# A change to a kernel

A Trainium2 kernel in raw Bass. Each change is traced through the code before it is run; then its result is given, and at the end why.

## The inputs

From the reference program:

~~~python
D_MODEL = 1024
BATCH = 1
SEQ = 512
DEPTH = 1
CHUNK = 64
N_META = 16
BLOCK = 128
N_MIXERS = 3
POOL_WINDOWS = (2, 4, 8, 16)
N_POOL_GROUPS = len(POOL_WINDOWS)
POOL_GROUP = D_MODEL // N_POOL_GROUPS
SWA_HEAD_DIM = 64
SWA_Q_HEADS = D_MODEL // SWA_HEAD_DIM
SWA_KV_HEADS = 2
SWA_WINDOW = 128
SWA_WINDOW_CHUNKS = SWA_WINDOW // CHUNK
DIFF_HEAD_DIM = 64
DIFF_HEADS = D_MODEL // (2 * DIFF_HEAD_DIM)
DIFF_EPS = 1e-5
N_EXPERTS = 32
TOP_K = 4
D_EXPERT = D_MODEL
SWIGLU_ALPHA = 1.702
SWIGLU_LIMIT = 7.0
MOE_BLOCK = 128
DEEPNORM_ALPHA = (2 * DEPTH) ** 0.25
DEEPNORM_BETA = (8 * DEPTH) ** -0.25
LN_EPS = 1e-5
N_POOL_LAYERS = len(range(0, DEPTH, N_MIXERS))
N_SWA_LAYERS = len(range(1, DEPTH, N_MIXERS))
N_DIFF_LAYERS = len(range(2, DEPTH, N_MIXERS))
kernel_name = "hybrid_pool_swa_diff_moe_trunk"
F32 = jnp.float32
~~~

The reference program's inputs, by name, type and shape:

~~~text
x: float32 [1, 512, 1024]
meta_tokens: float32 [16, 1024]
pool_w: float32 [1, 4, 256, 256]
pool_scale: float32 [1, 1024]
swa_wqkv: float32 [0, 1024, 1280]
swa_bqkv: float32 [0, 1280]
swa_wo: float32 [0, 1024, 1024]
swa_bo: float32 [0, 1024]
swa_sinks: float32 [0, 16]
diff_wqkv: float32 [0, 1024, 3072]
diff_wo: float32 [0, 1024, 1024]
diff_lambda: float32 [0, 4, 64]
diff_subln_g: float32 [0, 128]
router_w: float32 [1, 32, 1024]
router_b: float32 [1, 32]
moe_wgu: float32 [1, 32, 1024, 2048]
moe_bgu: float32 [1, 32, 2048]
moe_wd: float32 [1, 32, 1024, 1024]
moe_bd: float32 [1, 32, 1024]
ln_g: float32 [1, 2, 1024]
ln_b: float32 [1, 2, 1024]
~~~

## The kernel

This version passes the check below. Parts that the changes do not touch are left out, as marked.

~~~python
from contextlib import ExitStack
import numpy as np
import concourse.bass as bass
from concourse import mybir
P = 128
SEQ, D, META = 512, 1024, 16
NT = SEQ // P
KD = D // P
WINDOWS = (2, 4, 8, 16)
NG = len(WINDOWS)
GW = D // NG
E, TOPK, F = 32, 4, 1024
BANK = 512
NB = 3
ALPHA = 2.0 ** 0.25
LN_EPS = 1e-5
LIMIT, SWISH = 7.0, 1.702
EP = E + 1
BQ = 2 * F // 4
# ... lines 20 to 53 stand in the diff
            return ctx.enter_context(nc.sbuf_tensor(name, shape, dt))
        def sem(name):
            return ctx.enter_context(nc.semaphore(name))
        h1_dram = nc.dram_tensor("h1_rows", [SEQ, D], F32, kind="Internal").ap()
        acc_dram = nc.dram_tensor("acc_rows", [SEQ + P, D], F32, kind="Internal").ap()
        gub_dram = nc.dram_tensor("gu_bias_parts", [NB, E, 2 * F], BF16, kind="Internal").ap()
        db_dram = nc.dram_tensor("d_bias_parts", [NB, E, D], BF16, kind="Internal").ap()
# ... lines 61 to 74 stand in the diff
        var = sb("var", [P, NT])
# ... lines 76 to 84 stand in the diff
        topf = sb("topf", [P, NT, 8])
# ... lines 86 to 93 stand in the diff
        value = sb("value", [P, NT, EP, 2])
        tri16 = sb("tri16", [P, P], BF16)
        ones16 = sb("ones16", [P, P], BF16)
# ... lines 97 to 124 stand in the diff
        ps_t = ctx.enter_context(nc.psum_tensor("ps_t", [P, 2, BANK], F32))
        x_landed = [sem(f"x_landed{t}") for t in range(NT)]
        consts_landed = sem("consts_landed")
# ... lines 128 to 146 left out
        h1_stored = sem("h1_stored")
        acc_stored = sem("acc_stored")
# ... lines 149 to 153 left out
        bias_stored = sem("bias_stored")
        zeros_set = sem("zeros_set")
        small_cast = sem("small_cast")
# ... lines 157 to 159 left out
        chosen_ready = sem("chosen_ready")
        ranked = sem("ranked")
# ... lines 162 to 170 stand in the diff
        db_used = sem("db_used")
        hot_step = sem("hot_step")
        hot_used = sem("hot_used")
# ... lines 174 to 180 stand in the diff
        y_free = sem("y_free")
# ... lines 182 to 188 stand in the diff
        x_tables = sem("x_tables")
        x_step = sem("x_step")
# ... lines 191 to 196 left out
        x_turned = sem("x_turned")
        x_xt = sem("x_xt")
# ... lines 199 to 204 left out
        x_hturned = sem("x_hturned")
        x_ht = sem("x_ht")
# ... lines 207 to 210 left out
        wide2_landed = sem("wide2_landed")
# ... lines 212 to 223 left out
        def turn(dst, src):
            for k in range(KD):
                last = nc.tensor.transpose(dst[:, k // 4, (k % 4) * P:(k % 4 + 1) * P],
                                           src[:, k * P:(k + 1) * P], ident)
            return last
        def gate_up_bias():
            for n in range(4):
                last = nc.tensor.matmul(ps_gu[:, n, :], three16[:], gu_bias[:, n * BANK:(n + 1) * BANK],
                                        start=True, stop=False)
            return last
        def gate_up(k):
            for n in range(4):
# ... lines 236 to 241 stand in the diff
                                        start=True, stop=False)
            return last
        def down(k):
            for n in range(2):
# ... lines 246 to 251 stand in the diff
            return last
        block = ctx.enter_context(nc.Block())
        @block.sync
        def _(sp):
# ... lines 256 to 261 stand in the diff
                sp.dma_start(gu_ring[:, k, :], wgu_v[e, :, k, :]).then_inc(gu_landed[k], 16)
            def load_wd(e, k2):
                sp.dma_start(wd_ring[:, 2 * k2:2 * k2 + 2, :], wd_v[e, :, 2 * k2:2 * k2 + 2, :])\
                    .then_inc(wd_landed[k2], 16)
            def load_gu_bias(e):
# ... lines 267 to 276 stand in the diff
            load_d_bias(0)
# ... lines 278 to 301 stand in the diff
                sp.wait_ge(x_tables, 1)
                for j in range(MORE):
                    with sp.Fori(0, E) as e:
# ... lines 305 to 321 left out
        def _(act):
# ... lines 323 to 326 left out
            act.dma_start(brow[:, BQ:], bd[0].rearrange("e (q n) -> (e q) n", q=4)).then_inc(biases_landed, 16)
            act.dma_start(wide[:, 1, :], ln_g[0, 0].partition_broadcast(P)).then_inc(wide_landed, 16)
            act.dma_start(wide[:, 2, :], ln_b[0, 0].partition_broadcast(P)).then_inc(wide_landed, 16)
            act.dma_start(rwt[:], router_wt.rearrange("(k p) e -> p k e", p=P)).then_inc(router_landed, 16)
# ... lines 331 to 340 stand in the diff
                    if t >= 2:
                        act.wait_ge(mixed, t - 1)
                    copy_turned(turned[:, t % 2], ps_gu[:, 2 * (t % 2):2 * (t % 2) + 2, :])\
# ... lines 344 to 354 left out
            for t in range(NT):
# ... lines 356 to 360 left out
                copy_turned(turned[:, t % 2], ps_gu[:, 2 * (t % 2):2 * (t % 2) + 2, :]).then_inc(h1_copied, 1)
                nc.scalar.activation(z[:, t, :], h1[:, t, :], ACT.Copy, scale=ALPHA).then_inc(h1_scaled, 1)
# ... lines 363 to 393 stand in the diff
            largest = act.value_load(most[0:1, 0:1], min_val=0, max_val=SEQ)
            with act.If(largest > P):
                act.wait_ge(x_tables, 1)
                with act.Fori(0, NX) as n:
                    need = act.value_load(over_i[0:1, bass.ds(n, 1)], min_val=0, max_val=1)
# ... lines 399 to 409 stand in the diff
                act.wait_ge(last_var, t + 1)
                nc.scalar.activation(std[:, t:t + 1], var[:, t:t + 1], ACT.Sqrt).then_inc(last_std, 1)
        @block.gpsimd
        def _(pool):
            nc.gpsimd.memset(prev[:], 0.0).then_inc(meta_cleared, 1)
            nc.gpsimd.memset(gu_bias[:], 0.0).then_inc(zeros_set, 1)
            nc.gpsimd.memset(d_bias[:], 0.0).then_inc(zeros_set, 1)
            pool.sem_inc(y_free, 1)
# ... lines 418 to 430 stand in the diff
                pool.wait_ge(gained, t + 1)
                nc.gpsimd.tensor_tensor(h1[:, t, :], h1[:, t, :], wide[:, 2, :], ALU.add).then_inc(h1_ready, 1)
            pool.wait_ge(h1_stored, 16 * NT)
            pool.wait_ge(h1_scaled, NT)
            pool.wait_ge(gidx_ready, 3)
            gather().then_inc(xg_landed, 16)
# ... lines 437 to 460 stand in the diff
            with pool.If(largest > P):
                pool.wait_ge(x_tables, 1)
                pool.sem_inc(x_free, 1)
# ... lines 464 to 477 left out
            for t in range(NT):
                pool.wait_ge(last_gained, t + 1)
                nc.gpsimd.tensor_tensor(h1[:, t, :], h1[:, t, :], wide[:, 2, :], ALU.add).then_inc(last_ready, 1)
        @block.vector
        def _(dve):
# ... lines 483 to 491 stand in the diff
            dve.wait_ge(biases_landed, 32)
            nc.vector.tensor_copy(bpart[:, 0, :], brow).then_inc(bias_step, 1)
            dve.wait_ge(bias_step, 1)
            nc.vector.tensor_tensor(bres, brow, bpart[:, 0, :], ALU.subtract).then_inc(bias_step, 1)
# ... lines 496 to 578 left out
            dve.wait_ge(ranked, 1)
            nc.vector.scalar_tensor_tensor(out=place[:, :, 0:E],
                                           in0=ps_y[:, 1, 0:NT * E].rearrange("p (t e) -> p t e", t=NT), scalar=1.0,
                                           in1=chosen[:], op0=ALU.add, op1=ALU.mult).then_inc(place_ready, 1)
# ... lines 583 to 650 stand in the diff
                for j in range(MORE):
                    nc.vector.tensor_scalar(over[:, j * E:(j + 1) * E], count[:], float(P * (j + 1)), None, ALU.is_gt)\
# ... lines 653 to 687 left out
            for t in range(NT + 1):
# ... lines 689 to 698 left out
                if t >= 1:
                    dve.wait_ge(last_std, t)
                    inverse_root(t - 1, last_rstd)
                    nc.vector.tensor_scalar(h1[:, t - 1, :], xin[:, t - 1, :], mv[:, t - 1, 0:1], rstd[:, t - 1:t],
                                            ALU.subtract, ALU.mult).then_inc(last_normed, 1)
                    dve.wait_ge(last_normed, t)
                    nc.vector.tensor_tensor(h1[:, t - 1, :], h1[:, t - 1, :], wide[:, 1, :], ALU.mult)\
# ... lines 706 to 712 stand in the diff
                    pe.wait_ge(meta_landed, 16)
                if t >= 2:
                    pe.wait_ge(pooled_copied, t - 1)
# ... lines 716 to 722 stand in the diff
                last.then_inc(pooled, 1)
            def mix_rows(t):
# ... lines 725 to 728 left out
                dst = (ps_y if t % 2 == 0 else ps_t)[:].rearrange("p b n -> p (b n)")
                for g in range(NG):
                    for k in range(2):
                        last = nc.tensor.matmul(dst[:, g * GW:(g + 1) * GW], turned[:, t % 2, 2 * g + k, :],
# ... lines 733 to 758 left out
            for t in range(NT):
                dst = rank[:, t * E:(t + 1) * E]
# ... lines 761 to 763 left out
            for t in range(NT):
                last = nc.tensor.matmul(ps_t[:, 1, 0:E], ones16[:], chosen16[:, t, :], start=(t == 0),
                                        stop=(t == NT - 1))
            last.then_inc(ranked, 1)
            listed = ps_t[:, 0, 0:2]
            pe.wait_ge(hot_step, 2)
            pe.wait_ge(logits_read, NT)
# ... lines 771 to 829 stand in the diff
                with pe.Fori(0, NX) as n:
                    need = pe.value_load(over_i[0:1, bass.ds(n, 1)], min_val=0, max_val=1)
                    with pe.If(need > 0):
                        q = pe.value_load(seq_i[0:1, bass.ds(n, 1)], min_val=1, max_val=NX)
# ... lines 834 to 840 stand in the diff
                        for k in range(KD):
# ... lines 842 to 860 stand in the diff
    nc = bacc.Bacc("TRN2", target_bir_lowering=False, num_devices=1)
# ... lines 862 to 869 left out
~~~

## The check

Each version is built for the chip and then run in the instruction-level simulator with its race detector on. The run must end, and the outputs must be finite and agree with the reference within bounds. A version can fail by a data race, a semaphore race, a deadlock, NaN or inf, wrong values, a read of memory that it has not written, or a refusal by the build. The simulator fills memory that was never written with NaN and refuses most reads of bytes that still belong to an earlier tile.

## Change 1, to the kernel above

~~~diff
--- before.py
+++ after.py
@@ -20,34 +20,59 @@
 ABSENT = 4096
 MORE = SEQ // P - 1
 NX = MORE * E
-F32, BF16, I32, U32 = mybir.dt.float32, mybir.dt.bfloat16, mybir.dt.int32, mybir.dt.uint32
+F32, F32R, BF16 = mybir.dt.float32, mybir.dt.float32r, mybir.dt.bfloat16
+I32, U32 = mybir.dt.int32, mybir.dt.uint32
 ALU, ACT, AX = mybir.AluOpType, mybir.ActivationFunctionType, mybir.AxisListType
-C_ID, C_BAND = 0, P
-C_SLOT = C_BAND + NG * 2 * P
+GU, DN = 0, 1
+UNITS = [(GU, k) for k in range(KD)] + [(DN, j) for j in range(KD // 2)]
+WHOLE = [(GU, 2), (GU, 5), (DN, 1)]
+SPLIT = [u for u in UNITS if u not in WHOLE]
+RING = 3
+SG, SA = sum(u[0] == GU for u in SPLIT), len(SPLIT)
+WG, WA = len(UNITS[:KD]) - SG, len(WHOLE)
+UW = 2 * F
+assert SA % RING == 0 and (GU, KD - 1) in SPLIT and (DN, KD // 2 - 1) in SPLIT
+def nth(e, unit):
+    like, gates_up, both = (SPLIT, SG, SA) if unit in SPLIT else (WHOLE, WG, WA)
+    i = like.index(unit)
+    if isinstance(e, int) and e == 0:
+        return i
+    if isinstance(e, int) and e == E:
+        return gates_up + both * (E - 1) + i - gates_up
+    return e * both + (gates_up - both + i)
+def ring_slot(e, unit):
+    i = SPLIT.index(unit)
+    if isinstance(e, int) and e in (0, E):
+        return (nth(e, unit)) % RING
+    return (SG + i) % RING
+C_ID = 0
+C_SLOT = C_ID + P
 C_EXP = C_SLOT + P
-C_TRI = C_EXP + E
-C_ONE3 = C_TRI + P
-C_TOK = C_ONE3 + P
+C_TOK = C_EXP + E
 C_SPARE = C_TOK + NT
 C_ALL = C_SPARE + 1
+M_BAND = 0
+M_TRI = M_BAND + NG * 2 * P
+M_ONE3 = M_TRI + P
+M_ALL = M_ONE3 + P
 def shape_constants():
-    c = np.zeros((P, C_ALL), np.float32)
+    c, m = np.zeros((P, C_ALL), np.float32), np.zeros((P, M_ALL), np.float32)
     i = np.arange(P)
+    s, t = i[:, None], i[None, :]
     c[:, C_ID:C_ID + P] = np.eye(P)
-    s, t = i[:, None], i[None, :]
+    c[:, C_SLOT:C_SLOT + P] = i + 1
+    c[:, C_EXP:C_EXP + E] = np.arange(E)
+    c[:, C_TOK:C_TOK + NT] = i[:, None] + P * np.arange(NT) - ABSENT
+    c[:, C_SPARE] = SEQ + i
     for g, win in enumerate(WINDOWS):
         own = ((s <= t) & (s > t - win)) / win - (s == t)
         before = (s - P > t - win) / win
-        at = C_BAND + g * 2 * P
-        c[:, at:at + P], c[:, at + P:at + 2 * P] = own, before
-    c[:, C_SLOT:C_SLOT + P] = i + 1
-    c[:, C_EXP:C_EXP + E] = np.arange(E)
-    c[:, C_TRI:C_TRI + P] = s < t
-    c[:NB, C_ONE3:C_ONE3 + P] = 1
-    c[:, C_TOK:C_TOK + NT] = i[:, None] + P * np.arange(NT) - ABSENT
-    c[:, C_SPARE] = SEQ + i
-    return c
-def trunk(nc, x, meta, consts, pool_w, pool_scale, router_wt, router_b, wgu, bgu, wd, bd, ln_g, ln_b, out):
+        at = M_BAND + g * 2 * P
+        m[:, at:at + P], m[:, at + P:at + 2 * P] = own, before
+    m[:, M_TRI:M_TRI + P] = s < t
+    m[:NB, M_ONE3:M_ONE3 + P] = 1
+    return c, m
+def trunk(nc, x, meta, consts, masks, pool_w, pool_scale, router_wt, router_b, wgu, bgu, wd, bd, ln_g, ln_b, out):
     ctx = ExitStack()
     with ctx:
         def sb(name, shape, dt=F32):
@@ -61,14 +86,6 @@
         cst = sb("cst", [P, C_ALL])
         gu_ring = sb("gu_ring", [P, KD, 2 * F])
         wd_ring = sb("wd_ring", [P, KD, D])
-        xin = sb("xin", [P, NT, D])
-        prev = sb("prev", [P, D])
-        turned = sb("turned", [P, 2, KD, P])
-        pw = sb("pw", [P, NG * 2, GW])
-        z = sb("z", [P, NT, D])
-        h1 = sb("h1", [P, NT, D])
-        wide = sb("wide", [P, 3, D])
-        rwt = sb("rwt", [P, KD, E])
         rb = sb("rb", [P, E])
         stats = sb("stats", [P, NT, 2, 6])
         mv = sb("mv", [P, NT, 2])
@@ -76,9 +93,6 @@
         std = sb("std", [P, NT])
         rstd = sb("rstd", [P, NT])
         fix = sb("fix", [P, NT])
-        brow = z[:, 2, 0:BQ + D // 4]
-        bres = z[:, 3, 0:BQ + D // 4]
-        bpart = sb("bpart", [P, NB, BQ + D // 4], BF16)
         logit = sb("logit", [P, NT, E])
         top = sb("top", [P, NT, 8])
         topi = sb("topi", [P, NT, 8], U32)
@@ -86,8 +100,6 @@
         gexp = sb("gexp", [P, NT, TOPK])
         gsum = sb("gsum", [P, NT])
         gates = sb("gates", [P, NT, TOPK])
-        pick = xin[:, 0, 0:NT * TOPK * E].rearrange("p (t k e) -> p t k e", t=NT, k=TOPK)
-        pickg = xin[:, 1, 0:NT * TOPK * E].rearrange("p (t k e) -> p t k e", t=NT, k=TOPK)
         chosen = sb("chosen", [P, NT, E])
         chosen16 = sb("chosen16", [P, NT, E], BF16)
         place = sb("place", [P, NT, EP])
@@ -97,28 +109,51 @@
         three16 = sb("three16", [P, P], BF16)
         count = sb("count", [1, E])
         most = sb("most", [1, 1], I32)
-        hot = xin[:, 3, 0:NT * P].rearrange("p (t s) -> p t s", t=NT)
+        hot = sb("hot", [P, NT, P])
         val = sb("val", [P, NT, 2])
         slot = sb("slot", [P, EP, 2])
         gidx = sb("gidx", [P, 1], I32)
         sidx_all = sb("sidx_all", [P, EP], I32)
         sidx = sb("sidx", [P, 1], I32)
-        xg = h1[:, 0, :]
-        xt = h1[:, 2, :].rearrange("p (k n) -> p k n", n=P)
-        gate = z[:, 0, :]
-        sig = z[:, 1, :]
-        up = z[:, 2, :]
-        hid = z[:, 3, :]
-        ht = h1[:, 3, :].rearrange("p (k n) -> p k n", n=P)
-        y = h1[:, 1, :]
         gu_bias = sb("gu_bias", [P, 2 * F], BF16)
         d_bias = sb("d_bias", [P, D], BF16)
-        place_x = xin[:, 2, 0:NT * NX].rearrange("p (t n) -> p t n", t=NT)
+        place_x = sb("place_x", [P, NT, NX])
         over = sb("over", [1, NX])
         seq_f = sb("seq_f", [1, NX])
         over_i = sb("over_i", [1, NX], I32)
         seq_i = sb("seq_i", [1, NX], I32)
         slot_x = sb("slot_x", [P, 2])
+        with ExitStack() as early:
+            def sb_early(name, shape, dt=F32):
+                return early.enter_context(nc.sbuf_tensor(name, shape, dt))
+            xin = sb_early("xin", [P, NT, D])
+            wide = sb_early("wide", [P, 3, D])
+            prev = sb_early("prev", [P, D])
+            pw = sb_early("pw", [P, NG * 2, GW])
+            msk = sb_early("msk", [P, M_ALL])
+            turned = sb_early("turned", [P, 2, KD, P])
+            bpart = sb_early("bpart", [P, NB, BQ + D // 4], BF16)
+            rwt = sb_early("rwt", [P, KD, E])
+            z = sb_early("z", [P, NT, D])
+            h1 = sb_early("h1", [P, NT, D])
+        brow, bres = z[:, 2, 0:BQ + D // 4], z[:, 3, 0:BQ + D // 4]
+        pick = turned[:, 0].rearrange("p k n -> p (k n)")[:, 0:NT * TOPK * E]\
+            .rearrange("p (t k e) -> p t k e", t=NT, k=TOPK)
+        pickg = turned[:, 0].rearrange("p k n -> p (k n)")[:, NT * TOPK * E:]\
+            .rearrange("p (t k e) -> p t k e", t=NT, k=TOPK)
+        high = sb("high", [P, RING, UW], F32R)
+        low = sb("low", [P, RING, UW], F32R)
+        xt_high = sb("xt_high", [P, KD, P], F32R)
+        xt_low = sb("xt_low", [P, KD, P], F32R)
+        ht_high = sb("ht_high", [P, KD, P], F32R)
+        ht_low = sb("ht_low", [P, KD, P], F32R)
+        xt = sb("xt", [P, KD, P])
+        ht = sb("ht", [P, KD, P])
+        gate = sb("gate", [P, F])
+        sig = sb("sig", [P, F])
+        up = sb("up", [P, F])
+        xg = sb("xg", [P, D])
+        y = sb("y", [P, D])
         ident = cst[:, C_ID:C_ID + P]
         ps_gu = ctx.enter_context(nc.psum_tensor("ps_gu", [P, 4, BANK], F32))
         ps_y = ctx.enter_context(nc.psum_tensor("ps_y", [P, 2, BANK], F32))
@@ -162,9 +197,11 @@
         place_ready = sem("place_ready")
         most_ready = sem("most_ready")
         gu_landed = [sem(f"gu_landed{k}") for k in range(KD)]
-        gu_used = sem("gu_used")
         wd_landed = [sem(f"wd_landed{k}") for k in range(KD // 2)]
-        wd_used = sem("wd_used")
+        high_ready = sem("high_ready")
+        low_ready = sem("low_ready")
+        split_used = sem("split_used")
+        whole_used = sem("whole_used")
         gub_landed = sem("gub_landed")
         gub_used = sem("gub_used")
         db_landed = sem("db_landed")
@@ -174,7 +211,9 @@
         gidx_ready = sem("gidx_ready")
         xg_landed = sem("xg_landed")
         xg_turned = sem("xg_turned")
-        xt_ready = sem("xt_ready")
+        xt_high_ready = sem("xt_high_ready")
+        xt_low_ready = sem("xt_low_ready")
+        xt_whole_ready = sem("xt_whole_ready")
         act_step = sem("act_step")
         gate_ready = sem("gate_ready")
         up_ready = sem("up_ready")
@@ -182,7 +221,9 @@
         sig_ready = sem("sig_ready")
         hid_ready = sem("hid_ready")
         hid_turned = sem("hid_turned")
-        ht_ready = sem("ht_ready")
+        ht_high_ready = sem("ht_high_ready")
+        ht_low_ready = sem("ht_low_ready")
+        ht_whole_ready = sem("ht_whole_ready")
         y_ready = sem("y_ready")
         sidx_ready = sem("sidx_ready")
         rows_added = sem("rows_added")
@@ -236,6 +277,15 @@
                 last = nc.tensor.matmul(ps_gu[:, n, :], xt[:, k, :], gu_ring[:, k, n * BANK:(n + 1) * BANK],
                                         start=False, stop=(k == KD - 1))
             return last
+        def gate_up_parts(k, s):
+            for n in range(4):
+                cols = slice(n * BANK, (n + 1) * BANK)
+                nc.tensor.matmul(ps_gu[:, n, :], xt_high[:, k, :], high[:, s, cols], start=False, stop=False)
+                nc.tensor.matmul(ps_gu[:, n, :], xt_high[:, k, :], low[:, s, cols], start=False, stop=False)
+            for n in range(4):
+                last = nc.tensor.matmul(ps_gu[:, n, :], xt_low[:, k, :], high[:, s, n * BANK:(n + 1) * BANK],
+                                        start=False, stop=(k == KD - 1))
+            return last
         def down_bias():
             for n in range(2):
                 last = nc.tensor.matmul(ps_y[:, n, :], three16[:], d_bias[:, n * BANK:(n + 1) * BANK],
@@ -246,6 +296,22 @@
                 last = nc.tensor.matmul(ps_y[:, n, :], ht[:, k, :], wd_ring[:, k, n * BANK:(n + 1) * BANK],
                                         start=False, stop=(k == KD - 1))
             return last
+        def down_parts(j, s):
+            for k in (2 * j, 2 * j + 1):
+                for n in range(2):
+                    at = (k % 2) * D + n * BANK
+                    nc.tensor.matmul(ps_y[:, n, :], ht_high[:, k, :], high[:, s, at:at + BANK],
+                                     start=False, stop=False)
+                    nc.tensor.matmul(ps_y[:, n, :], ht_high[:, k, :], low[:, s, at:at + BANK],
+                                     start=False, stop=False)
+                for n in range(2):
+                    at = (k % 2) * D + n * BANK
+                    last = nc.tensor.matmul(ps_y[:, n, :], ht_low[:, k, :], high[:, s, at:at + BANK],
+                                            start=False, stop=(k == KD - 1))
+            return last
+        def raw(unit):
+            kind, i = unit
+            return gu_ring[:, i, :] if kind == GU else wd_ring[:, 2 * i:2 * i + 2, :].rearrange("p k n -> p (k n)")
         def list_slots(bank):
             for t in range(NT):
                 last = nc.tensor.matmul(bank, hot[:, t, :], val[:, t, :], start=(t == 0), stop=(t == NT - 1))
@@ -256,6 +322,7 @@
             for t in range(NT):
                 sp.dma_start(xin[:, t, :], x[0, t * P:(t + 1) * P, :]).then_inc(x_landed[t], 16)
                 if t == 0:
+                    sp.dma_start(msk[:], masks).then_inc(consts_landed, 16)
                     sp.dma_start(cst[:], consts).then_inc(consts_landed, 16)
             sp.dma_start(pw[:], pool_w[0].rearrange("g (k p) n -> p (g k) n", p=P)).then_inc(pw_landed, 16)
             def load_gu(e, k):
@@ -267,10 +334,15 @@
                 sp.dma_start(gu_bias[0:NB, :], gub_dram[:, e, :]).then_inc(gub_landed, 16)
             def load_d_bias(e):
                 sp.dma_start(d_bias[0:NB, :], db_dram[:, e, :]).then_inc(db_landed, 16)
+            def reuse(e, unit):
+                if unit in SPLIT:
+                    sp.wait_ge(low_ready, nth(e, unit) + 1)
+                else:
+                    sp.wait_ge(whole_used, nth(e, unit) + 1)
             for k in range(KD):
                 load_gu(0, k)
-            for k2 in range(KD // 2):
-                load_wd(0, k2)
+            for j in range(KD // 2):
+                load_wd(0, j)
             sp.wait_ge(bias_stored, 32 * NB)
             sp.wait_ge(zeros_set, 2)
             load_gu_bias(0)
@@ -278,24 +350,30 @@
             sp.wait_ge(gub_used, 1)
             load_gu_bias(1)
             for k in range(KD):
-                sp.wait_ge(gu_used, k + 1)
+                reuse(0, (GU, k))
                 load_gu(1, k)
-            with sp.Fori(2, E) as e:
-                sp.wait_ge(db_used, e - 1)
-                load_d_bias(e - 1)
-                for k2 in range(KD // 2):
-                    sp.wait_ge(wd_used, (e - 2) * (KD // 2) + (k2 + 1))
-                    load_wd(e - 1, k2)
+            def ahead(e):
                 sp.wait_ge(gub_used, e)
                 load_gu_bias(e)
                 for k in range(KD):
-                    sp.wait_ge(gu_used, (e - 1) * KD + (k + 1))
+                    reuse(e - 1, (GU, k))
                     load_gu(e, k)
+                sp.wait_ge(db_used, e - 1)
+                load_d_bias(e - 1)
+                for j in range(KD // 2):
+                    reuse(e - 1, (DN, j))
+                    load_wd(e - 1, j)
+            ahead(2)
+            with sp.Fori(3, E) as e:
+                ahead(e)
             sp.wait_ge(db_used, E - 1)
             load_d_bias(E - 1)
-            for k2 in range(KD // 2):
-                sp.wait_ge(wd_used, (E - 2) * (KD // 2) + k2 + 1)
-                load_wd(E - 1, k2)
+            for j in range(KD // 2):
+                reuse(E - 1, (DN, j))
+                load_wd(E - 1, j)
+            sp.wait_ge(split_used, nth(E, (DN, KD // 2 - 1)) + 1)
+            sp.dma_start(wide[:, 1, :], ln_g[0, 1].partition_broadcast(P)).then_inc(wide2_landed, 16)
+            sp.dma_start(wide[:, 2, :], ln_b[0, 1].partition_broadcast(P)).then_inc(wide2_landed, 16)
             sp.wait_ge(most_ready, 1)
             largest = sp.value_load(most[0:1, 0:1], min_val=0, max_val=SEQ)
             with sp.If(largest > P):
@@ -331,10 +409,25 @@
             act.dma_start(rb[:], router_b[0].partition_broadcast(P)).then_inc(router_landed, 16)
             def copy_turned(dst, src):
                 return nc.scalar.activation(dst.rearrange("p (b k) n -> p b (k n)", b=2), src, ACT.Copy)
+            def copy_whole(dst, kind):
+                ks = [i for w, i in WHOLE if w == kind] if kind == GU else \
+                    [k for w, i in WHOLE if w == kind for k in (2 * i, 2 * i + 1)]
+                for k in ks:
+                    last = nc.scalar.activation(dst[:, k, :], ps_t[:, k // 4, (k % 4) * P:(k % 4 + 1) * P], ACT.Copy)
+                return last
+            def high_part(e, unit):
+                n = nth(e, unit)
+                if not (isinstance(n, int) and n < RING):
+                    act.wait_ge(split_used, n + 1 - RING)
+                if unit[0] == GU:
+                    act.wait_ge(gu_landed[unit[1]], e * 16 + 16)
+                else:
+                    act.wait_ge(wd_landed[unit[1]], e * 16)
+                nc.scalar.activation(high[:, ring_slot(e, unit), :], raw(unit), ACT.Copy).then_inc(high_ready, 1)
             def sigmoid():
-                return nc.scalar.activation(sig, gate, ACT.Sigmoid, scale=SWISH)
+                return nc.scalar.activation(sig[:], gate[:], ACT.Sigmoid, scale=SWISH)
             def weigh(g):
-                return nc.scalar.activation(y.rearrange("p (b n) -> p b n", b=2), ps_y[:], ACT.Copy, scale=g)
+                return nc.scalar.activation(y[:].rearrange("p (b n) -> p b n", b=2), ps_y[:], ACT.Copy, scale=g)
             for t in range(NT + 2):
                 if t < NT:
                     act.wait_ge(pooled, t + 1)
@@ -363,31 +456,49 @@
                 act.wait_ge(h1_scaled, t + 1)
                 act.dma_start(acc_dram[t * P:(t + 1) * P, :], z[:, t, :]).then_inc(acc_stored, 16)
             act.dma_start(acc_dram[SEQ:SEQ + P, :], z[:, 0, :]).then_inc(acc_stored, 16)
-            act.dma_start(wide[:, 1, :], ln_g[0, 1].partition_broadcast(P)).then_inc(wide2_landed, 16)
-            act.dma_start(wide[:, 2, :], ln_b[0, 1].partition_broadcast(P)).then_inc(wide2_landed, 16)
             act.wait_ge(exp_in, 1)
             nc.scalar.activation(gexp[:], gexp[:], ACT.Exp).then_inc(exp_done, 1)
+            def iteration(e):
+                first, second = isinstance(e, int) and e == 0, isinstance(e, int) and e == 1
+                for unit in UNITS:
+                    if unit in SPLIT and not (first and unit[0] == DN):
+                        high_part(e, unit)
+                    if unit == (GU, 2) and not (first or second):
+                        act.wait_ge(split_used, nth(e - 1, (DN, KD // 2 - 1)) + 1)
+                        act.wait_ge(y_free, e - 1)
+                        weigh(slot[:, e - 2:e - 1, 1] if isinstance(e, int) else slot[:, bass.ds(e - 2, 1), 1])\
+                            .then_inc(y_ready, 1)
+                    if unit == (GU, KD - 1) and not first:
+                        act.wait_ge(hid_turned, e)
+                        copy_turned(ht_high[:], ps_t[:]).then_inc(ht_high_ready, 1)
+                        copy_whole(ht, DN).then_inc(ht_whole_ready, 1)
+                    if unit == (DN, 2):
+                        act.wait_ge(xg_turned, e + 2)
+                        copy_turned(xt_high[:], ps_t[:]).then_inc(xt_high_ready, 1)
+                        copy_whole(xt, GU).then_inc(xt_whole_ready, 1)
+                act.wait_ge(gate_ready, e + 1)
+                sigmoid().then_inc(sig_ready, 1)
             act.wait_ge(h1_stored, 16 * NT)
             act.wait_ge(acc_stored, 16 * (NT + 1))
+            act.wait_ge(bias_stored, 32 * NB)
+            act.wait_ge(ranked, 1)
             act.wait_ge(xg_turned, 1)
-            copy_turned(xt, ps_t[:]).then_inc(xt_ready, 1)
-            act.wait_ge(xg_turned, 2)
-            copy_turned(xt, ps_t[:]).then_inc(xt_ready, 1)
-            act.wait_ge(gate_ready, 1)
-            sigmoid().then_inc(sig_ready, 1)
-            act.wait_ge(hid_turned, 1)
-            copy_turned(ht, ps_t[:]).then_inc(ht_ready, 1)
-            with act.Fori(1, E) as e:
-                act.wait_ge(xg_turned, e + 2)
-                copy_turned(xt, ps_t[:]).then_inc(xt_ready, 1)
-                act.wait_ge(gate_ready, e + 1)
-                sigmoid().then_inc(sig_ready, 1)
-                act.wait_ge(wd_used, e * (KD // 2))
-                act.wait_ge(y_free, e)
-                weigh(slot[:, bass.ds(e - 1, 1), 1]).then_inc(y_ready, 1)
-                act.wait_ge(hid_turned, e + 1)
-                copy_turned(ht, ps_t[:]).then_inc(ht_ready, 1)
-            act.wait_ge(wd_used, E * (KD // 2))
+            copy_turned(xt_high[:], ps_t[:]).then_inc(xt_high_ready, 1)
+            copy_whole(xt, GU).then_inc(xt_whole_ready, 1)
+            iteration(0)
+            iteration(1)
+            with act.Fori(2, E) as e:
+                iteration(e)
+            act.wait_ge(split_used, nth(E - 1, (DN, KD // 2 - 1)) + 1)
+            act.wait_ge(y_free, E - 1)
+            weigh(slot[:, E - 2, 1:2]).then_inc(y_ready, 1)
+            act.wait_ge(hid_turned, E)
+            copy_turned(ht_high[:], ps_t[:]).then_inc(ht_high_ready, 1)
+            copy_whole(ht, DN).then_inc(ht_whole_ready, 1)
+            for unit in UNITS[KD:]:
+                if unit in SPLIT:
+                    high_part(E, unit)
+            act.wait_ge(split_used, nth(E, (DN, KD // 2 - 1)) + 1)
             act.wait_ge(y_free, E)
             weigh(slot[:, E - 1, 1:2]).then_inc(y_ready, 1)
             act.wait_ge(most_ready, 1)
@@ -399,11 +510,11 @@
                     with act.If(need > 0):
                         q = act.value_load(seq_i[0:1, bass.ds(n, 1)], min_val=1, max_val=NX)
                         act.wait_ge(x_turned, q)
-                        copy_turned(xt, ps_t[:]).then_inc(x_xt, 1)
+                        copy_turned(xt[:], ps_t[:]).then_inc(x_xt, 1)
                         act.wait_ge(x_gate, q)
                         sigmoid().then_inc(x_sig, 1)
                         act.wait_ge(x_hturned, q)
-                        copy_turned(ht, ps_t[:]).then_inc(x_ht, 1)
+                        copy_turned(ht[:], ps_t[:]).then_inc(x_ht, 1)
                         act.wait_ge(x_d, q)
                         weigh(slot_x[:, 1:2]).then_inc(x_y, 1)
             for t in range(NT):
@@ -418,13 +529,13 @@
             last_row, last_sum = pool.to_reg(SEQ - 1), pool.to_reg(SEQ + P - 1)
             def gather():
                 return nc.gpsimd.indirect_dma_start(
-                    out=xg, out_offset=None, in_=h1_dram,
+                    out=xg[:], out_offset=None, in_=h1_dram,
                     in_offset=bass.IndirectOffsetOnAxis(ap=gidx[:, 0:1], axis=0),
                     bounds_check=last_row, oob_is_err=False)
             def scatter():
                 return nc.gpsimd.indirect_dma_start(
                     out=acc_dram, out_offset=bass.IndirectOffsetOnAxis(ap=sidx[:, 0:1], axis=0),
-                    in_=y, in_offset=None,
+                    in_=y[:], in_offset=None,
                     bounds_check=last_sum, oob_is_err=True, compute_op=ALU.add)
             pool.wait_ge(wide_landed, 48)
             for t in range(NT):
@@ -437,24 +548,30 @@
             pool.wait_ge(gidx_ready, 6)
             pool.wait_ge(xg_turned, 1)
             gather().then_inc(xg_landed, 16)
-            with pool.Fori(1, E) as e:
-                listed_e1, turned_e, added_e = pool.to_reg(e * 3 + 6), pool.to_reg(e + 1), pool.to_reg(e * 16)
+            pool.wait_ge(gidx_ready, 9)
+            pool.wait_ge(xg_turned, 2)
+            gather().then_inc(xg_landed, 16)
+            with pool.Fori(2, E) as e:
+                listed_e1, turned_e, before = pool.to_reg(e * 3 + 6), pool.to_reg(e + 1), pool.to_reg(e - 1)
+                added = pool.to_reg((e - 1) * 16)
                 pool.wait_ge(h1_stored, 16 * NT)
                 pool.wait_ge(gidx_ready, listed_e1)
                 pool.wait_ge(xg_turned, turned_e)
                 gather().then_inc(xg_landed, 16)
-                nc.gpsimd.tensor_copy(sidx[:], sidx_all[:, bass.ds(e - 1, 1)]).then_inc(sidx_ready, 1)
+                nc.gpsimd.tensor_copy(sidx[:], sidx_all[:, bass.ds(e - 2, 1)]).then_inc(sidx_ready, 1)
                 pool.wait_ge(acc_stored, 16 * (NT + 1))
-                pool.wait_ge(sidx_ready, e)
-                pool.wait_ge(y_ready, e)
+                pool.wait_ge(sidx_ready, before)
+                pool.wait_ge(y_ready, before)
                 scatter().then_inc(rows_added, 16)
-                pool.wait_ge(rows_added, added_e)
+                pool.wait_ge(rows_added, added)
                 pool.sem_inc(y_free, 1)
-            nc.gpsimd.tensor_copy(sidx[:], sidx_all[:, E - 1:E]).then_inc(sidx_ready, 1)
-            pool.wait_ge(sidx_ready, E)
-            pool.wait_ge(y_ready, E)
-            scatter().then_inc(rows_added, 16)
-            pool.wait_ge(rows_added, E * 16)
+            for e in (E - 2, E - 1):
+                nc.gpsimd.tensor_copy(sidx[:], sidx_all[:, e:e + 1]).then_inc(sidx_ready, 1)
+                pool.wait_ge(sidx_ready, e + 1)
+                pool.wait_ge(y_ready, e + 1)
+                scatter().then_inc(rows_added, 16)
+                pool.wait_ge(rows_added, (e + 1) * 16)
+                pool.sem_inc(y_free, 1)
             pool.wait_ge(xg_landed, (E + 1) * 16)
             pool.wait_ge(most_ready, 1)
             largest = pool.value_load(most[0:1, 0:1], min_val=0, max_val=SEQ)
@@ -483,9 +600,9 @@
             nc.vector.memset(ones16[:], 1.0).then_inc(small_cast, 1)
             nc.vector.memset(place[:], 0.0).then_inc(small_cast, 1)
             nc.vector.memset(value[:], 0.0).then_inc(small_cast, 1)
-            dve.wait_ge(consts_landed, 16)
-            nc.vector.tensor_copy(tri16[:], cst[:, C_TRI:C_TRI + P]).then_inc(small_cast, 1)
-            nc.vector.tensor_copy(three16[:], cst[:, C_ONE3:C_ONE3 + P]).then_inc(small_cast, 1)
+            dve.wait_ge(consts_landed, 32)
+            nc.vector.tensor_copy(tri16[:], msk[:, M_TRI:M_TRI + P]).then_inc(small_cast, 1)
+            nc.vector.tensor_copy(three16[:], msk[:, M_ONE3:M_ONE3 + P]).then_inc(small_cast, 1)
             dve.wait_ge(small_cast, 5)
             nc.vector.tensor_copy(value[:, :, 0:E, 0],
                                   cst[:, C_TOK:C_TOK + NT].unsqueeze(2).to_broadcast([P, NT, E])).then_inc(small_cast, 1)
@@ -583,68 +700,96 @@
             dve.wait_ge(place_ready, 2)
             def one_hot(at):
                 return nc.vector.tensor_tensor(
-                    hot, at.to_broadcast([P, NT, P]),
+                    hot[:], at.to_broadcast([P, NT, P]),
                     cst[:, C_SLOT:C_SLOT + P].unsqueeze(1).to_broadcast([P, NT, P]), ALU.is_equal)
             listed = ps_t[:, 0, 0:2]
-            one_hot(place[:, :, 0:1]).then_inc(hot_step, 1)
-            nc.vector.tensor_copy(val[:], value[:, :, 0, :]).then_inc(hot_step, 1)
-            dve.wait_ge(hot_used, 1)
-            nc.vector.tensor_copy(slot[:, 0, :], listed).then_inc(gidx_ready, 1)
-            nc.vector.tensor_scalar(sidx_all[:, 0:1], listed[:, 0:1], float(ABSENT), cst[:, C_SPARE:C_SPARE + 1],
-                                    ALU.add, ALU.min).then_inc(gidx_ready, 1)
-            nc.vector.tensor_scalar(gidx[:], listed[:, 0:1], float(ABSENT), None, ALU.add).then_inc(gidx_ready, 1)
+            def list_part(e):
+                if isinstance(e, int):
+                    at, what = place[:, :, e:e + 1], value[:, :, e, :]
+                else:
+                    at = place[:, :, bass.ds(e, 1)]
+                    what = value[:, :, bass.ds(e, 1), :].rearrange("p t o c -> p t (o c)")
+                one_hot(at).then_inc(hot_step, 1)
+                nc.vector.tensor_copy(val[:], what).then_inc(hot_step, 1)
+            def read_list(e):
+                if isinstance(e, int):
+                    slot_e, sidx_e = slot[:, e, :], sidx_all[:, e:e + 1]
+                else:
+                    slot_e = slot[:, bass.ds(e, 1), :].rearrange("p o c -> p (o c)")
+                    sidx_e = sidx_all[:, bass.ds(e, 1)]
+                dve.wait_ge(hot_used, e + 1)
+                if not (isinstance(e, int) and e == 0):
+                    dve.wait_ge(xg_landed, e * 16)
+                nc.vector.tensor_copy(slot_e, listed).then_inc(gidx_ready, 1)
+                nc.vector.tensor_scalar(sidx_e, listed[:, 0:1], float(ABSENT), cst[:, C_SPARE:C_SPARE + 1],
+                                        ALU.add, ALU.min).then_inc(gidx_ready, 1)
+                nc.vector.tensor_scalar(gidx[:], listed[:, 0:1], float(ABSENT), None, ALU.add).then_inc(gidx_ready, 1)
+            list_part(0)
+            read_list(0)
             nc.vector.tensor_copy(count[:], ps_t[0:1, 1, 0:E]).then_inc(route_step, 1)
             dve.wait_ge(route_step, rs + 6 + 2 * NT)
             nc.vector.tensor_reduce(most[:], count[:], AX.X, ALU.max).then_inc(most_ready, 1)
             def clamp_gate():
-                return nc.vector.tensor_scalar(gate, ps_gu[:, 0:2, :].rearrange("p b n -> p (b n)"), LIMIT, None,
+                return nc.vector.tensor_scalar(gate[:], ps_gu[:, 0:2, :].rearrange("p b n -> p (b n)"), LIMIT, None,
                                                ALU.min)
             def clamp_up():
-                return nc.vector.tensor_scalar(up, ps_gu[:, 2:4, :].rearrange("p b n -> p (b n)"), LIMIT, -LIMIT,
+                return nc.vector.tensor_scalar(up[:], ps_gu[:, 2:4, :].rearrange("p b n -> p (b n)"), LIMIT, -LIMIT,
                                                ALU.min, ALU.max)
             def up_gate():
-                return nc.vector.scalar_tensor_tensor(out=up, in0=up, scalar=1.0, in1=gate,
+                return nc.vector.scalar_tensor_tensor(out=up[:], in0=up[:], scalar=1.0, in1=gate[:],
                                                       op0=ALU.add, op1=ALU.mult)
             def hidden():
-                return nc.vector.tensor_tensor(hid, up, sig, ALU.mult)
-            one_hot(place[:, :, 1:2]).then_inc(hot_step, 1)
-            nc.vector.tensor_copy(val[:], value[:, :, 1, :]).then_inc(hot_step, 1)
-            dve.wait_ge(hot_used, 2)
-            dve.wait_ge(xg_landed, 16)
-            nc.vector.tensor_copy(slot[:, 1, :], listed).then_inc(gidx_ready, 1)
-            nc.vector.tensor_scalar(sidx_all[:, 1:2], listed[:, 0:1], float(ABSENT), cst[:, C_SPARE:C_SPARE + 1],
-                                    ALU.add, ALU.min).then_inc(gidx_ready, 1)
-            nc.vector.tensor_scalar(gidx[:], listed[:, 0:1], float(ABSENT), None, ALU.add).then_inc(gidx_ready, 1)
-            dve.wait_ge(acc_stored, 16 * (NT + 1))
-            dve.wait_ge(gu_used, KD)
-            clamp_gate().then_inc(gate_ready, 1)
-            clamp_up().then_inc(up_ready, 1)
-            dve.wait_ge(gate_ready, 1)
-            dve.wait_ge(up_ready, 1)
-            up_gate().then_inc(act_step, 1)
-            dve.wait_ge(act_step, 1)
-            dve.wait_ge(sig_ready, 1)
-            hidden().then_inc(hid_ready, 1)
-            with dve.Fori(1, E) as e:
-                one_hot(place[:, :, bass.ds(e + 1, 1)]).then_inc(hot_step, 1)
-                nc.vector.tensor_copy(val[:], value[:, :, bass.ds(e + 1, 1), :].rearrange("p t o c -> p t (o c)"))\
-                    .then_inc(hot_step, 1)
-                dve.wait_ge(hot_used, e + 2)
-                dve.wait_ge(xg_landed, e * 16 + 16)
-                nc.vector.tensor_copy(slot[:, bass.ds(e + 1, 1), :].rearrange("p o c -> p (o c)"), listed)\
-                    .then_inc(gidx_ready, 1)
-                nc.vector.tensor_scalar(sidx_all[:, bass.ds(e + 1, 1)], listed[:, 0:1], float(ABSENT),
-                                        cst[:, C_SPARE:C_SPARE + 1], ALU.add, ALU.min).then_inc(gidx_ready, 1)
-                nc.vector.tensor_scalar(gidx[:], listed[:, 0:1], float(ABSENT), None, ALU.add).then_inc(gidx_ready, 1)
-                dve.wait_ge(gu_used, e * KD + KD)
-                clamp_gate().then_inc(gate_ready, 1)
-                clamp_up().then_inc(up_ready, 1)
+                return nc.vector.tensor_tensor(up[:], up[:], sig[:], ALU.mult)
+            def low_part(e, unit):
+                dve.wait_ge(high_ready, nth(e, unit) + 1)
+                s = ring_slot(e, unit)
+                nc.vector.tensor_tensor(low[:, s, :], raw(unit), high[:, s, :].bitcast(F32), ALU.subtract)\
+                    .then_inc(low_ready, 1)
+            def low_turned(dst, top_part):
+                return nc.vector.tensor_tensor(dst[:].rearrange("p k n -> p (k n)"),
+                                               ps_t[:].rearrange("p b n -> p (b n)"),
+                                               top_part[:].rearrange("p k n -> p (k n)").bitcast(F32), ALU.subtract)
+            def iteration(e):
+                first = isinstance(e, int) and e == 0
+                for unit in UNITS:
+                    if unit in SPLIT and not (first and unit[0] == DN):
+                        low_part(e, unit)
+                    if unit == (GU, 0):
+                        list_part(e + 1)
+                    if unit == (GU, 3):
+                        read_list(e + 1)
+                    if unit == (GU, KD - 1) and not first:
+                        dve.wait_ge(ht_high_ready, e)
+                        dve.wait_ge(ht_whole_ready, e)
+                        low_turned(ht_low, ht_high).then_inc(ht_low_ready, 1)
+                    if unit == (DN, 2):
+                        dve.wait_ge(xt_high_ready, e + 2)
+                        dve.wait_ge(xt_whole_ready, e + 2)
+                        low_turned(xt_low, xt_high).then_inc(xt_low_ready, 1)
+                        dve.wait_ge(split_used, nth(e, (GU, KD - 1)) + 1)
+                        clamp_gate().then_inc(gate_ready, 1)
+                        clamp_up().then_inc(up_ready, 1)
                 dve.wait_ge(gate_ready, e + 1)
                 dve.wait_ge(up_ready, e + 1)
                 up_gate().then_inc(act_step, 1)
                 dve.wait_ge(act_step, e + 1)
                 dve.wait_ge(sig_ready, e + 1)
                 hidden().then_inc(hid_ready, 1)
+            dve.wait_ge(acc_stored, 16 * (NT + 1))
+            dve.wait_ge(h1_stored, 16 * NT)
+            dve.wait_ge(xt_high_ready, 1)
+            dve.wait_ge(xt_whole_ready, 1)
+            low_turned(xt_low, xt_high).then_inc(xt_low_ready, 1)
+            iteration(0)
+            iteration(1)
+            with dve.Fori(2, E) as e:
+                iteration(e)
+            dve.wait_ge(ht_high_ready, E)
+            dve.wait_ge(ht_whole_ready, E)
+            low_turned(ht_low, ht_high).then_inc(ht_low_ready, 1)
+            for unit in UNITS[KD:]:
+                if unit in SPLIT:
+                    low_part(E, unit)
             dve.wait_ge(most_ready, 1)
             largest = dve.value_load(most[0:1, 0:1], min_val=0, max_val=SEQ)
             with dve.If(largest > P):
@@ -706,7 +851,7 @@
                         .then_inc(last_gained, 1)
         @block.tensor
         def _(pe):
-            pe.wait_ge(consts_landed, 16)
+            pe.wait_ge(consts_landed, 32)
             def pool_rows(t):
                 pe.wait_ge(x_landed[t], 16)
                 if t == 0:
@@ -716,7 +861,7 @@
                 before = prev[:, :] if t == 0 else xin[:, t - 1, :]
                 for c in range(KD):
                     dst = ps_gu[:, 2 * (t % 2) + c // 4, (c % 4) * P:(c % 4 + 1) * P]
-                    band = cst[:, C_BAND + (c // 2) * 2 * P:C_BAND + (c // 2 + 1) * 2 * P]
+                    band = msk[:, M_BAND + (c // 2) * 2 * P:M_BAND + (c // 2 + 1) * 2 * P]
                     cols = slice(c * P, (c + 1) * P)
                     nc.tensor.matmul(dst, xin[:, t, cols], band[:, 0:P], start=True, stop=False)
                     last = nc.tensor.matmul(dst, before[:, cols], band[:, P:2 * P], start=False, stop=True)
@@ -771,59 +916,67 @@
             list_slots(listed).then_inc(hot_used, 1)
             pe.wait_ge(xg_landed, 16)
             pe.wait_ge(most_ready, 1)
-            turn(ps_t, xg).then_inc(xg_turned, 1)
-            pe.wait_ge(gub_landed, 16)
-            gate_up_bias().then_inc(gub_used, 1)
-            pe.wait_ge(xt_ready, 1)
-            for k in range(KD):
-                pe.wait_ge(gu_landed[k], 16)
-                last = gate_up(k)
-                last.then_inc(gu_used, 1)
-                if k == 1:
-                    pe.wait_ge(hot_step, 4)
-                    list_slots(listed).then_inc(hot_used, 1)
-            pe.wait_ge(xg_landed, 32)
-            turn(ps_t, xg).then_inc(xg_turned, 1)
-            pe.wait_ge(hid_ready, 1)
-            pe.wait_ge(xt_ready, 2)
-            turn(ps_t, hid).then_inc(hid_turned, 1)
-            with pe.Fori(1, E) as e:
+            turn(ps_t, xg[:]).then_inc(xg_turned, 1)
+            def gate_up_unit(e, k):
+                if (GU, k) in SPLIT:
+                    pe.wait_ge(low_ready, nth(e, (GU, k)) + 1)
+                    gate_up_parts(k, ring_slot(e, (GU, k))).then_inc(split_used, 1)
+                else:
+                    pe.wait_ge(gu_landed[k], e * 16 + 16)
+                    gate_up(k).then_inc(whole_used, 1)
+            def down_unit(e, j):
+                if (DN, j) in SPLIT:
+                    pe.wait_ge(low_ready, nth(e, (DN, j)) + 1)
+                    down_parts(j, ring_slot(e, (DN, j))).then_inc(split_used, 1)
+                else:
+                    pe.wait_ge(wd_landed[j], e * 16)
+                    down(2 * j)
+                    down(2 * j + 1).then_inc(whole_used, 1)
+            def iteration(e):
+                first = isinstance(e, int) and e == 0
                 pe.wait_ge(gub_landed, e * 16 + 16)
-                pe.wait_ge(up_ready, e)
-                pe.wait_ge(gate_ready, e)
+                if not first:
+                    pe.wait_ge(up_ready, e)
+                    pe.wait_ge(gate_ready, e)
                 gate_up_bias().then_inc(gub_used, 1)
-                pe.wait_ge(xt_ready, e + 1)
+                pe.wait_ge(xt_low_ready, e + 1)
+                pe.wait_ge(xt_whole_ready, e + 1)
                 for k in range(KD):
-                    pe.wait_ge(gu_landed[k], e * 16 + 16)
-                    gate_up(k).then_inc(gu_used, 1)
+                    gate_up_unit(e, k)
                     if k == 1:
                         pe.wait_ge(hot_step, e * 2 + 4)
-                        pe.wait_ge(ht_ready, e)
                         list_slots(listed).then_inc(hot_used, 1)
+                    if k == 4 and not first:
+                        pe.wait_ge(hid_ready, e)
+                        pe.wait_ge(gidx_ready, e * 3 + 6)
+                        turn(ps_t, up[:]).then_inc(hid_turned, 1)
+                if not first:
+                    pe.wait_ge(ht_low_ready, e)
+                    pe.wait_ge(ht_whole_ready, e)
                 pe.wait_ge(xg_landed, e * 16 + 32)
-                turn(ps_t, xg).then_inc(xg_turned, 1)
-                pe.wait_ge(db_landed, e * 16)
-                pe.wait_ge(ht_ready, e)
-                down_bias().then_inc(db_used, 1)
-                for k in range(KD):
-                    if k % 2 == 0:
-                        pe.wait_ge(wd_landed[k // 2], e * 16)
-                    last = down(k)
-                    if k % 2 == 1:
-                        last.then_inc(wd_used, 1)
-                pe.wait_ge(hid_ready, e + 1)
-                pe.wait_ge(xt_ready, e + 2)
-                turn(ps_t, hid).then_inc(hid_turned, 1)
+                turn(ps_t, xg[:]).then_inc(xg_turned, 1)
+                if not first:
+                    pe.wait_ge(db_landed, e * 16)
+                    if not (isinstance(e, int) and e == 1):
+                        pe.wait_ge(y_ready, e - 1)
+                    down_bias().then_inc(db_used, 1)
+                    for j in range(KD // 2):
+                        down_unit(e, j)
+            iteration(0)
+            iteration(1)
+            with pe.Fori(2, E) as e:
+                iteration(e)
+            pe.wait_ge(hid_ready, E)
+            pe.wait_ge(xt_low_ready, E + 1)
+            pe.wait_ge(xt_whole_ready, E + 1)
+            turn(ps_t, up[:]).then_inc(hid_turned, 1)
             pe.wait_ge(db_landed, E * 16)
             pe.wait_ge(y_ready, E - 1)
-            pe.wait_ge(ht_ready, E)
             down_bias()
-            for k in range(KD):
-                if k % 2 == 0:
-                    pe.wait_ge(wd_landed[k // 2], E * 16)
-                last = down(k)
-                if k % 2 == 1:
-                    last.then_inc(wd_used, 1)
+            pe.wait_ge(ht_low_ready, E)
+            pe.wait_ge(ht_whole_ready, E)
+            for j in range(KD // 2):
+                down_unit(E, j)
             largest = pe.value_load(most[0:1, 0:1], min_val=0, max_val=SEQ)
             with pe.If(largest > P):
                 pe.wait_ge(x_tables, 1)
@@ -834,7 +987,7 @@
                         pe.wait_ge(x_hot, q * 2)
                         list_slots(listed).then_inc(x_listed, 1)
                         pe.wait_ge(x_rows, q * 16)
-                        turn(ps_t, xg).then_inc(x_turned, 1)
+                        turn(ps_t, xg[:]).then_inc(x_turned, 1)
                         pe.wait_ge(x_weights, q * (16 * (KD + 3)))
                         pe.wait_ge(x_xt, q)
                         gate_up_bias()
@@ -842,19 +995,19 @@
                             last = gate_up(k)
                         last.then_inc(x_gu, 1)
                         pe.wait_ge(x_hid, q)
-                        turn(ps_t, hid).then_inc(x_hturned, 1)
+                        turn(ps_t, up).then_inc(x_hturned, 1)
                         pe.wait_ge(x_ht, q)
                         down_bias()
                         for k in range(KD):
                             last = down(k)
                         last.then_inc(x_d, 1)
-_INS = ["x", "meta_tokens", "consts", "pool_w", "pool_scale", "router_wt", "router_b", "moe_wgu", "moe_bgu",
+_INS = ["x", "meta_tokens", "consts", "masks", "pool_w", "pool_scale", "router_wt", "router_b", "moe_wgu", "moe_bgu",
         "moe_wd", "moe_bd", "ln_g", "ln_b"]
 def kernel(**inputs):
     import concourse.bacc as bacc
     from concourse.bass_utils import run_bass_kernel_spmd
     given = {n: np.ascontiguousarray(a) for n, a in inputs.items()}
-    given["consts"] = shape_constants()
+    given["consts"], given["masks"] = shape_constants()
     given["router_wt"] = np.ascontiguousarray(given["router_w"][0].T)
     given["moe_wgu"] = given["moe_wgu"][0]
     given["moe_wd"] = given["moe_wd"][0]
~~~

### Trace

1. The diff, hunk by hunk.
- Header: F32R, UNITS/WHOLE/SPLIT, RING = 3, `nth`, `ring_slot`; constants split into `cst` (293 columns) and `msk` (1280).
- Buffers: `xin`, `wide`, `prev`, `pw`, `msk`, `turned`, `bpart`, `rwt`, `z`, `h1` go into an ExitStack that closes. `high`, `low`, `xt*`, `ht*`, `gate`, `sig`, `up`, `xg`, `y` follow on the same bytes. `hot` and `place_x` become separate, and `pick`/`pickg` move to `turned[:, 0]`.
- Semaphores: `gu_used`, `wd_used`, `xt_ready`, `ht_ready` give way to `high_ready`, `low_ready`, `split_used`, `whole_used` and three each for xt and ht.
- PE helpers: `gate_up_parts` (ps_gu), `down_parts` (ps_y).
- SP: `reuse`, `ahead`, a later `wide` reload. ACT: `high_part`, `copy_whole`, `iteration`. Pool: scatter lags one more trip. DVE: `low_part`, `low_turned`, `iteration`. PE: hidden-row transposes move to k == 4. Extra path: names only.

2. Space. Large persistent tensors: gu_ring 65536 + wd_ring 32768 + cst 1172 = 99476. Late tensors: high and low 49152, six 4 KiB xt/ht tensors 24576, gate/sig/up 12288, xg and y 8192, together 94208; the early set is 92672, so the late set decides. The small tensors with printed or inferable shapes come to about 16416 (hot 2048, gu_bias 4096, d_bias 2048, place_x 1536, four 384-byte rows, routing tables). Total about 210100. The Trainium skill gives about 208 KiB = 212992. About 2.8 KiB remains; alignment of some 45 small tensors fits in that.

3. Unit numbers. SPLIT is GU 0,1,3,4,6,7 and DN 0,2,3, so SG = 6, SA = 9; WG = 2, WA = 3. `nth(0, GU)` is 0..5. For e = 1: GU 6..11, DN 12..14. For e = 31: GU 276..281, DN 282..284. For E: 6 + 279 + i - 6 with i = 6..8 gives 285..287. WHOLE: e = 31 gives 92, 93, 94, and E gives 95. All are consecutive. `ring_slot` gives (6 + i) % 3 = i % 3, and 9e - 3 + i has that same residue.

4. Can `high` or `low` be overwritten too early? ACT waits `split_used, n + 1 - RING`: unit n - 3 is finished on PE. DVE's write of `low` waits `high_ready, n + 1`, so it follows that. DVE's earlier read of the same `high` slot precedes the PE use. Both rings close there.

5. Raw weights. SP waits `low_ready, nth + 1` or `whole_used`; DVE's subtraction follows ACT's copy, so both readers are finished. `ahead(2)` loads gate weights 2 after iteration 0's and 1's uses as counted by `reuse(1, ...)`, then down weights 1. Trips 3..31 load down weights 2..30, and the tail loads 31. ACT waits `wd_landed >= e * 16` for expert e - 1: e loads. At E it waits 512, which are 32 loads. The next load of a slot follows its consumers, so no second DMA mixes into a count.

6. Aliasing, by offset in KiB: xin 0-16, wide 16-28, prev 28-32, pw 32-40, msk 40-45, turned 45-53, bpart 53-57.5, rwt 57.5-58.5, z 58.5-74.5, h1 74.5-90.5. Late: high 0-24, low 24-48, xt_high 48, xt_low 52, ht_high 56, ht_low 60, xt 64, ht 68, gate 72, sig 76, up 80, xg 84, y 88-92.
Who still reads the old data? ACT waits h1_stored, acc_stored, `bias_stored, 32 * NB`, ranked and `xg_turned, 1` before its first late write. That covers DMA reads of z, h1 and bpart, and PE's reads of xin, msk, pw, rwt and turned, since matmuls complete in program order. DVE writes xt_low over bpart only after `xt_high_ready, 1`, which carries ACT's bias wait. The gather into xg over h1[2] and h1[3] waits h1_stored, h1_scaled and gidx_ready.

7. Is `pick` in `turned[:, 0]` written while router transposes still use it? Its use is in left-out lines. The printed `act.wait_ge(exp_in, 1)` shows one exponent step over all row tiles, which puts `pickg` after all logits; where `pick` is first written is not printed. DVE's reads precede gidx_ready and hence xg_turned, before ACT writes xt_high.

8. End of the run: SP reloads `wide` rows 1 and 2 at 20-28, in high slot 2 and low slot 0, after `split_used` reaches 288. Of the late buffers, the extra path uses only xt, ht, gate, sig, up, xg and y, so `wide` is safe. The final reload of xin and its wait are left out.

9. ps_t, trips 0 and 1. First, xg turned; ACT copies xt_high and xt; DVE waits both semaphores and then reads, so no two engines meet in a bank. PE waits `xt_low_ready, 1`, and after k = 1 lists slots into bank 0. DVE reads at (GU, 3) after `hot_used, 2`. PE's next turn waits `xg_landed, 32`, which needs gidx_ready 6, hence that read.
Trip 1: PE lists after xt_low_ready 2. At k = 4 it waits `hid_ready, 1` and `gidx_ready, 9`, then turns `up`. ACT copies at (GU, 7), DVE subtracts, and PE waits ht_low_ready before turning xg again. The chain closes.

10. Deadlock around that turn. ACT must issue GU 7 (n = 11) before it waits hid_turned 1; that needs split_used 9, namely n = 8 (GU 3), which PE finishes before k = 4. GU 4's low part does not depend on hid_turned. DN 0 (n = 12) needs split_used 10, GU 4. ACT at (DN, 2) waits `xg_turned, 3`, issued before PE's down units. DVE at (DN, 2) waits split_used 12, all gates of trip 1. No cycle appears.

11. ps_y and y. At e = 2, ACT waits split_used 15 and y_free 1, then weighs slot 0; PE's down_bias waits `y_ready, 1`. Pool trip 2 scatters 0 and raises y_free to 2. Trip 31 scatters 29, y_free 31, which meets `y_free, E - 1`. Tail e = 30 raises it to 32 for the last weigh. Pool's gather in trip e needs gidx 3e + 6 from DVE at GU 3, and ACT's weigh there needs only the previous Pool trip. Gathers: 3 + 30 = 33, matching `(E + 1) * 16`.

12. Gate buffers. `clamp_up` overwrites `up` in trip 1 after split_used 12, later than the k = 4 turn. ACT's read of `gate` is closed by sig_ready before the next clamp.

13. Operands. high, low, xt_high and xt_low are all written as F32R, and the three products are high·high, high·low, low·high, adding to the bf16 bias with `start=False`. `low_turned` has one PSUM input. `turn(ps_t, up)` passes a tensor that `turn` slices. `copy_whole` raises only on its last copy; ScalarE is strict FIFO per the Trainium skill. GU 2, 5 and k = 2, 3 are exactly what `gate_up` and `down` read.

14. consts_landed takes two DMAs and both printed waits ask for 32, the full sum.

15. No fault is found. The riskiest access is the overlay of xt_low and ht_high on bpart, closed by `act.wait_ge(bias_stored, 32 * NB)` and the xt_high_ready chain. What remains open is the unprinted first use of `pick` and the narrow space margin. A pass is the forecast.

Verdict before the run: it passes the check (chance of passing: 80 in 100).

### Result

The version passed the check.

## Why change 1 passed

A near version failed with a data race:

~~~text
PsumBankConflict: PSUM bank conflict (core 0): DVE READ(ps_t) and the earlier Activation READ(ps_t) both use PSUM bank 6, partitions 0-31, and nothing orders them: the earlier instruction is Activation instruction #42 and engine DVE is only synchronized with Activation instructions through #41.
Prior Instruction I-632 : ACT Activation out=[dt.float32@xt_set+256:[[1024, 128], [1, 128]]] in=[dt.float32@ps_t_set+256:[[1024, 128], [1, 128]], 0, 1, 0] func=ActivationFunctionType.Copy 
[cut]
~~~

From that version to this one:

~~~diff
--- before.py
+++ after.py
@@ -761,7 +761,9 @@
                     if unit == (GU, KD - 1) and not first:
                         dve.wait_ge(ht_high_ready, e)
+                        dve.wait_ge(ht_whole_ready, e)
                         low_turned(ht_low, ht_high).then_inc(ht_low_ready, 1)
                     if unit == (DN, 2):
                         dve.wait_ge(xt_high_ready, e + 2)
+                        dve.wait_ge(xt_whole_ready, e + 2)
                         low_turned(xt_low, xt_high).then_inc(xt_low_ready, 1)
                         dve.wait_ge(split_used, nth(e, (GU, KD - 1)) + 1)
@@ -777,4 +779,5 @@
             dve.wait_ge(h1_stored, 16 * NT)
             dve.wait_ge(xt_high_ready, 1)
+            dve.wait_ge(xt_whole_ready, 1)
             low_turned(xt_low, xt_high).then_inc(xt_low_ready, 1)
             iteration(0)
@@ -783,4 +786,5 @@
                 iteration(e)
             dve.wait_ge(ht_high_ready, E)
+            dve.wait_ge(ht_whole_ready, E)
             low_turned(ht_low, ht_high).then_inc(ht_low_ready, 1)
             for unit in UNITS[KD:]:
~~~

The easiest place to break is `ps_t`. ACT makes two kinds of copy from it: `copy_turned(xt_high[:], ps_t[:])`, then `copy_whole(xt, GU)` for k = 2 and 5. DVE then reads all of `ps_t` in `low_turned`. The high-part semaphore alone does not cover the later whole copies, so `dve.wait_ge(xt_whole_ready, ...)` and `dve.wait_ge(ht_whole_ready, ...)` before each `low_turned` keep the two engines apart.

The near version lacked exactly those four waits. Its message shows ACT copying `ps_t` at offset 256 to `xt` at offset 256, which is k = 2, and DVE synchronized only through Activation #41 while that copy is #42. #41 is likely the `xt_high` copy; the DVE instruction is not fully printed and is likely the first `low_turned(xt_low, xt_high)`. Bank 6 is the first bank of `ps_t`, after four banks of `ps_gu` and two of `ps_y`.

The deciding rule is in the message and in the Trainium skill's PSUM page: two engines on one bank and quadrant conflict, reads against reads included. The `ht` pair carries the same hazard; the cut message does not show it.

On a chip. No chip run of this version is shown, and a pass in the simulator leaves that open.

The trace in hindsight. The forecast was right. Step 9 decided it: "DVE waits both semaphores and then reads, so no two engines meet in a bank" is the protection that the near version lacked. Its trip 1 account names only the `ht` subtraction and `ht_low_ready`, not `ht_whole_ready`, though that wait is printed. Step 15 ranked the overlay on `bpart` as riskiest instead.

One count is off: step 2 speaks of "some 45 small tensors", and the printed code has 37; its byte total and margin are not affected. Recounted: unit numbers 285 to 287, `split_used` 9, 10, 12 and 15, 33 gathers, and 210100 bytes all agree.

Step 7 rested on left-out lines about `pick`, and step 8 leaves the reload of `xin` unseen. The pass settles the space margin and, for the simulated schedule, those overlays; the extra path may not have run.

To carry over. When a change splits one PSUM evacuation into several ScalarE copies with separate semaphores, check that a VectorE read of the same banks waits for the last copy, since two reads by different engines also conflict.
